# A change to a kernel

A Trainium2 kernel in raw Bass. Each change is traced through the code before it is run; then its result is given, and at the end why.

## The inputs

From the reference program:

~~~python
D_MODEL = 1024
BATCH = 1
SEQ = 512
DEPTH = 2
PLE_DIM = 256
N_EVEN = (DEPTH + 1) // 2
N_ODD = DEPTH // 2
RG_WIDTH = 512
RG_BLOCKS = 8
RG_BLOCK = RG_WIDTH // RG_BLOCKS
RG_CONV = 4
RG_C = 8.0
ML_HEADS = 4
ML_HEAD_DIM = 128
ML_WIDTH = ML_HEADS * ML_HEAD_DIM
ML_CONV = 4
ML_CHUNK = 64
HY_IN = 2 * RG_WIDTH + 4 * ML_WIDTH + 2 * ML_HEADS
HY_MIX = RG_WIDTH + ML_WIDTH
AT_HEADS = 16
AT_KV_HEADS = 4
AT_HEAD_DIM = 64
WINDOW = 128
ROPE_THETA = 10000.0
AT_QKV = (AT_HEADS + 2 * AT_KV_HEADS) * AT_HEAD_DIM
FF_DIM = 3 * D_MODEL
FF_CONV = 3
EPS = 1e-6
N_MIXERS = 4
MACARON_W = 0.5
D_FF = 2816
ROPE_BASE = 10000.0
REL_BUCKETS = 32
REL_MAX_DIST = 128
MLA_HEADS = 16
MLA_Q_RANK = 384
MLA_KV_RANK = 256
MLA_NOPE = 64
MLA_ROPE = 32
MLA_V = 64
MLA_Q_BLOCK = 128
RWKV_HEAD = 64
RWKV_HEADS = D_MODEL // RWKV_HEAD
RWKV_DECAY_LORA = 64
RWKV_A_LORA = 64
RWKV_GATE_LORA = 160
RWKV_GN_EPS = 64e-5
MOBA_HEADS = 16
MOBA_HEAD_DIM = D_MODEL // MOBA_HEADS
MOBA_BLOCK = 256
def setup_inputs(seed=0):
    out = dict(first_inputs(seed))
    for name, value in second_inputs(seed + 1).items():
        if name != "x":
            out[name + "_2"] = value
    return out
def setup_inputs(seed=0):
    import zlib
    import numpy as np
    out = dict(_drawn_inputs(seed))
    spreads = {}
    factors = {'norm_ple': 4.528,
     'rg_b_a': 8.0,
     'rg_b_x': 8.0,
     'ml_conv_b': 6.232,
     'at_q_norm': 8.0,
     'at_k_norm': 8.0,
     'at_sinks': 4.555,
     'ff_conv_b': 3.777,
     'mla_q_norm_2': 8.0,
     'mla_kv_norm_2': 4.984,
     'rwkv_wd1_2': 5.166,
     'rwkv_wd2_2': 4.75,
     'rwkv_a0_2': 4.839,
     'rwkv_gn_w_2': 12.382,
     'rwkv_gn_b_2': 29.003,
     'rwkv_k_k_2': 2.773,
     'rwkv_r_k_2': 3.326}
    for name, (base, spread) in spreads.items():
        noise = np.random.default_rng([zlib.crc32(name.encode()), seed]).standard_normal(out[name].shape)
        drawn = base * np.exp(spread * noise) if base else spread * noise
        out[name] = jnp.asarray(drawn.astype(out[name].dtype))
    for name, factor in factors.items():
        out[name] = (out[name] * factor).astype(out[name].dtype)
    return out
~~~

## The kernel

This version passes the check below. Parts that the changes do not touch are left out, as marked.

~~~python
from contextlib import ExitStack
import numpy as np
import concourse.bass as bass
from concourse import mybir
F32 = mybir.dt.float32
I32 = mybir.dt.int32
ALU = mybir.AluOpType
ACT = mybir.ActivationFunctionType
AX = mybir.AxisListType.X
P = 128
T = 512
NB = T // P
DB = 1024 // P
RING = 3
# ... lines 15 to 23 left out
def stage(name, products, smalls, blocks):
    STAGES.append((name, products, smalls, blocks))
def first_ffn(n):
    stage(f"norm{n}", 0, 0, 0)
    stage(f"up{n}", 0, 0, 2 * FF1 * DB)
    stage(f"down{n}", DB, 8, DB * FF1)
def second_ffn(n):
# ... lines 31 to 39 stand in the diff
first_ffn(1)
ple(2)
stage("norm3", 0, 0, 0)
stage("at_in", 12 + 4, 2 * 12, 12 * DB + 2 * DB)
stage("at", 32, 32 * 2, 0)
stage("at_out", DB, 0, DB * DB)
first_ffn(4)
ple(5)
second_ffn(6)
stage("norm7", 0, 0, 0)
stage("mla_in", 6, 3, 6 * DB)
stage("mla_q", 16, 16, 3 * 16)
stage("mla_k", 16, 0, 16)
stage("mla_v", 8, 0, 16)
stage("mla", 0, 0, 0)
stage("mla_out", DB, 0, DB * DB)
second_ffn(8)
second_ffn(9)
stage("norm10", 0, 0, 0)
stage("rw_in", 24 + 2 + 16 + 2, 8 + 32 + 8, 24 * DB + 2 * DB + 16 + 2 * DB)
stage("rw", 7 * 16, 8 * 16, 0)
stage("rw_g", 8 + 1, 16, 16)
stage("rw_out", DB, 0, DB * DB)
second_ffn(11)
stage("norm12", 0, 0, 0)
def starts():
    at, m, s, w = {}, 0, 0, 0
    for name, products, smalls, blocks in STAGES:
        at[name] = (m, s, w)
# ... lines 69 to 71 left out
AT = starts()
# ... lines 73 to 87 left out
def stream():
    tiles, place, skipped, plain = [], {}, 0, None
    for name, _, _, blocks in STAGES:
# ... lines 91 to 102 left out
        elif name == f"down{n}" and n in DOWNS:
# ... lines 104 to 107 left out
                                  [(8 * e, nk, w + skipped + (2 * q + e) * ff + k) for e in range(2)]))
            plain = None
        else:
# ... lines 111 to 116 stand in the diff
                if plain is None or plain == TILE:
                    tiles.append((None, []))
                    plain = 0
# ... lines 120 to 132 left out
STREAM, PLACE = stream()
TILE_OF = {what: n for n, (what, _) in enumerate(STREAM) if what}
QUARTER_TILES = {what: g for g, what in enumerate(TILE_OF)}
QUARTER_NAMES = list(TILE_OF)
# ... lines 137 to 147 left out
    return sum(what is None for what, _ in STREAM[:n + 1])
# ... lines 149 to 193 left out
    "rwkv_gn_w": 8, "rwkv_gn_b": 8, "c": 8, "inv_freq": 1, "eps": 1, "gn_eps": 1,
}
VAT, NV = {}, 0
# ... lines 197 to 209 stand in the diff
    c["ident"] = np.eye(P)
    c["ones"] = np.ones((P, P))
    c["halves"] = (i[:, None] // 64 == i[None, :] // 64) * 1.0
    turn = np.zeros((P, P))
    for j in range(P):
        turn[j + 32 if j % 64 < 32 else j - 32, j] = -1.0 if j % 64 < 32 else 1.0
    c["turn"] = turn
    turn = np.zeros((P, P))
    for j in range(64, 96):
        turn[j + 16 if j < 80 else j - 16, j] = -1.0 if j < 80 else 1.0
# ... lines 220 to 229 stand in the diff
    c["sel"] = sel.reshape(P, 512)
    k = np.arange(2 * P)
# ... lines 232 to 240 stand in the diff
        def sb(name, *shape):
            return ctx.enter_context(nc.sbuf_tensor(name, [P, *shape], F32))
        names = {}
        def S(name):
            if name not in names:
                names[name] = ctx.enter_context(nc.semaphore(name))
            return names[name]
        X = sb("residual", DB, T)
        H = sb("normed", DB, T)
        A = sb("area_a", 24, T)
        B = sb("area_b", 24, T)
        ring = sb("weight_ring", RING, TILE * P)
        TM = sb("temporary", 4, T)
        SQ = sb("squares", 2, T)
        RB = sb("rstd", T)
        PT = sb("per_layer_input", 2, T)
        D = sb("area_d", 10, T)
        RW = D[:, 0:5, :]
        V = sb("vector_columns", NV, 1)
        C = sb("constant_matrices", NC)
        MODS = sb("modulations", 144, 1)
        GS = sb("modulated_gains", 48, 1)
        SM = sb("small_columns", 96)
        SC = D[:, 5:8, :].rearrange("p a t -> p (a t)")
        SA = D[:, 8:10, :]
        bank = [ctx.enter_context(nc.psum_tensor(f"bank{b}", [P, T], F32)) for b in range(8)]
        def vec(name, j):
            return V[:, VAT[name] + j, :]
        def const(name, j=0, n=P):
            return C[:, CAT[name] + j * n:CAT[name] + (j + 1) * n]
        product_full, small_full = S("product_full"), S("small_full")
        product_done = [S(f"product_done{b}") for b in range(4)]
        small_done = [S(f"small_done{b}") for b in range(4)]
        def pbank(m):
            return bank[m % 4]
        def sbank(s):
            return bank[4 + s % 4]
        def full(eng, m):
            eng.wait_ge(product_full, m + 1)
        def done(eng, m):
            eng.wait_ge(product_done[m % 4], m // 4 + 1)
        def sfull(eng, s):
            eng.wait_ge(small_full, s + 1)
        def sdone(eng, s):
            eng.wait_ge(small_done[s % 4], s // 4 + 1)
        landed = [S(f"tile_landed{j}") for j in range(RING)]
        tile_used = S("tile_used")
        X_T = io["x"]
# ... lines 289 to 297 stand in the diff
        weight_sums = S("weight_sums")
        def part_is_full(eng, name, p, what):
            eng.wait_ge(part_full, PART[name, p, what] + 1)
        def part_is_taken(eng, name, p, what):
            eng.wait_ge(part_taken, TAKEN[name, p, what] + 1)
        def part_is_copied(eng, name, p, what):
            eng.wait_ge(part_copied, COPIED[name, p, what] + 1)
        def tile_landed(eng, n):
            eng.wait_ge(landed[n % RING], 16 * landings(n))
# ... lines 307 to 312 left out
        HALF = T // 2
        b_halves = B.rearrange("p a (e t) -> p (a e) t", t=HALF)
        tm_halves = TM.rearrange("p a (e t) -> p (a e) t", t=HALF)
        d_halves = D.rearrange("p a (e t) -> p (a e) t", t=HALF)
        half0, half1 = slice(0, HALF), slice(HALF, T)
# ... lines 318 to 328 left out
        def part_bank(what):
            return bank[PARTS.index(what)][:, half0]
        def x_updated(eng, n, k):
# ... lines 332 to 337 stand in the diff
            quartered = n and UPDATE[n].startswith("down") and int(UPDATE[n][4:]) in DOWNS
            return [k ^ 1 if quartered else k for k in range(DB)]
# ... lines 340 to 347 left out
        def ada_columns(g):
            return bank[7][:, 16:19]
# ... lines 350 to 419 left out
        def by_head(x):
            return x.rearrange("p (e t) -> p e t", t=P)
# ... lines 422 to 429 left out
        CARRY = SM[:, 0:32].rearrange("p (j c) -> p j c", c=NB)
        D32 = [TM[:, 0, :], TM[:, 2, :]]
        D32T = [TM[:, 1, :], TM[:, 3, :]]
        LOW_T = [D[:, 3, :], D[:, 4, :]]
        LOW32 = D[:, 2, :]
# ... lines 435 to 455 left out
        block = ctx.enter_context(nc.Block())
        @block.sync
# ... lines 458 to 464 stand in the diff
                for c in range(NB):
                    n = NB * g + c
                    sdone(sp, rw_in_small("low", 2 * n))
                    sdone(sp, rw_in_small("low", 2 * n + 1))
                    sp.dma_start(low_scratch[:, n * T:(n + 1) * T], staging(n)).then_inc(S(f"low_stored{n % 2}"), 16)
                for q in range(2):
                    sp.wait_ge(S(f"low_stored{q}"), 32 * (g + 1))
                if g == 2:
                    full(sp, rw_in("a2", 7))
                for b in range(4):
# ... lines 475 to 477 left out
                    sp.dma_start(small_blocks[g // 2][first:first + 16, :].rearrange("q (s t) -> q s t", t=32), source)\
                        .then_inc(S(f"blocks_gathered{g // 2}"), 16)
            def store_inverses(h):
                sp.wait_ge(S("inverted"), 2 * h + 2)
                sp.dma_start(inverse_scratch[h, 0], inverses[h]).then_inc(S("inverse_stored"), 16)
                sp.dma_start(inverse_scratch[h, 1], small_blocks[h]).then_inc(S("inverse_stored"), 16)
                sp.wait_ge(S("inverse_stored"), 32 * (h + 1))
            def load_step(i):
                c, g = STEPS[i]
                if i < 2:
                    sp.wait_ge(S("blocks_cleared"), 1)
                    for q in range(2):
                        sp.wait_ge(S(f"low_stored{q}"), 16 * 8)
                else:
                    sdone(sp, RW_SMALL["inv32_t", i - 2])
                    sfull(sp, RW_SMALL["low64", i - 2])
                for n, into in ((0, D32), (1, D32T)):
                    for b in range(4):
                        first = 32 * b + 16 * (g % 2) + 4 * c
                        source = inverse_scratch[g // 2, n, first:first + 4, :].rearrange("e (t s) -> t e s", s=32)
                        rows = slice(32 * b, 32 * b + 32)
                        sp.dma_start(by_head(into[i % 2])[rows, :, rows], source).then_inc(S(f"step_landed{i % 2}"), 16)
# ... lines 500 to 505 stand in the diff
                if n == rw_tile + 12:
                    store_low(2)
# ... lines 508 to 516 left out
                if n >= RING:
                    before = STREAM[n - RING][0]
                    if before is None:
                        sp.wait_ge(tile_used, plain_tiles(n - RING))
                    else:
                        part_is_full(sp, *before, "P4")
                for at, k, tile, place in pieces(n):
                    lower = n == rw_tile + 6 and at == 8
                    rows, of = (slice(64, P), slice(0, 64)) if lower else (slice(0, P), slice(0, P))
                    sp.dma_start(ring[rows, n % RING, at * P:(at + k) * P], tiles[tile][of, place * P:(place + k) * P])\
                        .then_inc(landed[n % RING], 16)
            for k in range(DB):
                sp.wait_ge(S("result_ready"), k + 1)
                sp.dma_start(io["out"][k * P:(k + 1) * P, :], H[:, k, :]).then_inc(S("result_stored"), 16)
            sp.wait_ge(S("result_stored"), 16 * DB)
        @block.gpsimd
        def _(po):
            po.dma_start(V[:, :, :], io["vectors"]).then_inc(S("vectors_landed"), 16)
            for k in range(DB):
                po.wait_ge(S(f"x_landed{k}"), 16)
            po.wait_ge(S("constants_landed"), 16)
            po.dma_start(B[:, 0:2, :], io["rg_blocks"]).then_inc(S("rg_blocks_landed"), 16)
            po.dma_start(RW[:, 0, :], io["v_bias"]).then_inc(S("v_bias_landed"), 16)
            po.dma_start(PT[:, :, :], io["p"][0]).then_inc(S("p0_landed"), 16)
            for h in range(4):
                for j in range(NB):
                    po.wait_ge(S("ml_exp"), 4 * h + j + 1)
                    w = B[:, 12 + 4 * (h % 2) + j, j * P:(j + 1) * P]
                    po.tensor_tensor(w, w, const("upto"), ALU.mult).then_inc(S("ml_masked"), 1)
# ... lines 546 to 563 left out
                    po.tensor_tensor(s4, w12, s2, ALU.subtract).then_inc(weight_sums, 1)
            full(po, AT["hy_out"][0] + DB - 1)
            weight_sums_of(1)
# ... lines 567 to 573 stand in the diff
                po.wait_ge(S("at_one_over"), v // 2 + 1)
                for e in range(2):
                    w = at_probs(v)[:, 256 * e + lo:256 * e + 256]
                    i = po.tensor_scalar(w, w, at_columns("one", v // 2)[:, 2 * (v % 2) + e:2 * (v % 2) + e + 1], None, ALU.mult)
                i.then_inc(S("at_probs"), 1)
            full(po, AT["at_out"][0] + DB - 1)
            weight_sums_of(4)
            full(po, AT["ple5"][0])
            weight_sums_of(6)
            x_updated(po, 7, 6)
            po.dma_start(B[:, 22:24, :], io["mla_tables"]).then_inc(S("mla_tables_landed"), 16)
            po.wait_ge(S("mla_key"), 1)
            po.tensor_copy(B[64:96, 0:16, :], B[64:96, 21:22, :].to_broadcast([32, 16, T]))\
# ... lines 587 to 592 left out
            full(po, AT["mla_out"][0])
            weight_sums_of(8)
            weight_sums_of(9)
            def invert(h, steps):
                low, x = small_blocks[h], inverses[h]
                if h == 0:
                    full(po, rw_in("k", 0))
# ... lines 600 to 606 left out
                for j in range(31):
                    below, upto = 31 - j, j + 1
# ... lines 609 to 639 left out
        def _(pe):
            at = {"m": 0, "s": 0, "w": 0, "free_inc": 0, "open": 0}
            def mm(out, lhsT, rhs, start, stop, inc=None):
                i = pe.matmul(out, lhsT, rhs, start=start, stop=stop)
                if inc is not None:
                    i.then_inc(inc, 1)
                elif at["free_inc"]:
                    i.then_inc(tile_used, at["free_inc"])
                    at["free_inc"] = 0
            def weight(n=1):
                w = at["w"]
                tile, b = PLACE[w]
                assert PLACE[w + n - 1] == (tile, b + n - 1)
                if b == 0:
                    at["free_inc"], at["open"] = at["free_inc"] + at["open"], 1
                    tile_landed(pe, tile)
                at["w"] = w + n
                return ring[:, tile % RING, b * P:(b + n) * P]
# ... lines 658 to 663 left out
            def small():
                s = at["s"]
                at["s"] += 1
                if s >= 4:
                    pe.wait_ge(small_done[s % 4], s // 4)
                return s
            def begin(name):
# ... lines 671 to 681 stand in the diff
                    if k == 5:
                        pe.wait_ge(S("squares_added"), 5 * (n + 1))
                    else:
                        if k == 6 and n == 9:
                            fill(bank[0], T, T)
                        pe.wait_ge(S("square_ready"), DB * n + k + 1)
# ... lines 688 to 694 stand in the diff
                    mm(norm_bank[:, t * P:(t + 1) * P], RSTD[:, t:t + 1].to_broadcast([P, P]), const("ident"), True, True,
                       S("rstd_spread") if t == NB - 1 else None)
                if 0 < n < 12:
                    fill(bank[0], *((T,) if n < 6 else (T, T, T) if n == 10 else (T, HALF)))
            def project(rhs, kb, ready, cols=P, rows=P):
                m = product()
                for k in range(kb):
                    ready(k)
                    mm(pbank(m)[0:cols, :], weight()[0:rows, 0:cols], rhs(k)[0:rows, :], k == 0, k == kb - 1,
                       product_full if k == kb - 1 else None)
                return m
            def normed(n):
                return lambda k: pe.wait_ge(S("normed_ready"), DB * n + k + 1)
            def settled(k):
                pass
            def token_major(rhs_of, kb, cols, ready):
                ms = []
                for k in range(kb):
                    ready(k)
                    w = weight(cols // P)
# ... lines 715 to 720 left out
            def columns(g):
                s = small()
                pe.wait_ge(S("ada_summed"), g + 1)
                for j in range(3):
                    mm(sbank(s)[:, j:j + 1], ada_sum(g)[:, j * P:(j + 1) * P], const("ones")[:, 0:1], True, True,
# ... lines 726 to 784 left out
            def down(n):
# ... lines 786 to 788 left out
                at_h = (ff // 2 + 1) * list(DOWNS).index(n)
# ... lines 790 to 804 left out
                                    c == len(parts) - 1, ready)
                at["w"] += DB * ff
# ... lines 807 to 817 stand in the diff
            w0 = AT["hy_in"][2]
            def filler(what, j):
                at["w"] = w0 + HY_PARTS[what][0] + DB * j
                project(h, DB, settled)
# ... lines 822 to 827 stand in the diff
                        for g in range(2):
                            s = small()
                            mm(sbank(s)[:, :], B[:, g, r * P:(r + 1) * P], B[:, 4 + r, :], True, True, small_full)
            at["w"] = w0 + HY_PARTS["gates"][0]
            mi, mf = product(), product()
            for k in range(DB):
                w = weight()
                mm(pbank(mi)[0:4, :], w[:, 0:4], h(k), k == 0, k == DB - 1, product_full if k == DB - 1 else None)
                mm(pbank(mf)[0:4, :], w[:, 4:8], h(k), k == 0, k == DB - 1, product_full if k == DB - 1 else None)
            def gate_columns():
                pe.wait_ge(S("gate_rows"), 2)
                s = small()
                for t in range(NB):
                    i = pe.transpose(sbank(s)[:, 4 * t:4 * t + 4], A[0:4, 20, t * P:(t + 1) * P], const("ident")[0:4, 0:4])
                i.then_inc(small_full, 1)
            def gate_row(row):
                for hd in range(4):
                    s = small()
                    mm(sbank(s)[:, :], C[0:4, CAT["sel"] + hd * P:CAT["sel"] + (hd + 1) * P],
# ... lines 847 to 900 left out
            for j in range(DB):
                project(y, DB, (lambda k: pe.wait_ge(S("y_rg"), k + 1) if k < 4 else pe.wait_ge(S("y_ml"), k - 3))
# ... lines 903 to 913 left out
            def turn(j):
# ... lines 915 to 1000 left out
            for j in range(17):
                if j < 16:
                    project(lambda k: B[:, 16 + k, :], 3,
                            (lambda k: pe.wait_ge(S("mla_normed"), k + 1)) if j == 0 else settled, cols=96)
# ... lines 1005 to 1070 left out
            w0 = AT["rw_in"][2]
            def rw_project(n, xs, rows, small_of):
                what = ("r", "k", "v", "w1", "a1", "g")[n]
                at["w"] = w0 + RW_PARTS[what][0]
                for j in range(rows):
                    project(xs, DB, (lambda k: pe.wait_ge(S("mixed"), mixed_with(what, k))) if j == 0 else settled)
# ... lines 1077 to 1256 left out
            def state(i):
# ... lines 1258 to 1260 left out
                halves = slice(0, 64), slice(64, P)
# ... lines 1262 to 1333 left out
            for j in range(DB):
                project(lambda k: B[:, k, :], DB,
                        (lambda k: done(pe, gn_gate(k))) if j == 0 else settled)
# ... lines 1337 to 1342 left out
        def _(act):
            count = {"n": 0}
            def a(out, in_, func, **kw):
                return act.activation(out, in_, func, **kw)
            def own(i):
                count["n"] += 1
                i.then_inc(S("scalar_step"), 1)
                act.wait_ge(S("scalar_step"), count["n"])
            def took(i, m):
                i.then_inc(product_done[m % 4], 1)
            def stook(i, s):
                i.then_inc(small_done[s % 4], 1)
            def square(n, i):
                k = x_order(n)[i]
                if n:
                    x_updated(act, n, k)
# ... lines 1359 to 1362 left out
                elif n:
                    act.wait_ge(S("norm_summed"), n)
# ... lines 1365 to 1376 stand in the diff
                    a(H[:, k, :], H[:, k, :], ACT.Identity, bias=MODS[:, 24 * (n - 6) + k, :]).then_inc(S("normed_ready"), 1)
            def ada_load(g):
# ... lines 1379 to 1382 left out
                act.dma_start(w[:, 0:k * P], io["weights"][b // TILE][:, b % TILE * P:]).then_inc(ada_landed[g % 2], 16)
                act.dma_start(w[:, k * P:24 * P], io["weights"][b // TILE + 1][:, 0:(24 - k) * P])\
                    .then_inc(ada_landed[g % 2], 16)
            def up_gelu(n, layer):
# ... lines 1387 to 1392 left out
                for p in range(FF1):
# ... lines 1394 to 1403 left out
                    for g in groups_done(p):
                        ada_load(GROUPS * layer + g + 2)
# ... lines 1406 to 1425 stand in the diff
            act.wait_ge(S("lambda_one_plus"), 1)
            a(SM[:, 12:16], SM[:, 8:12], ACT.Ln).then_inc(S("lambda_log"), 1)
            m0 = AT["hy_in"][0]
            def conv_input(j):
                full(act, m0 + j)
                if j >= 4:
                    act.wait_ge(S("conv_done"), j - 3)
                took(a(TM[:, j % 4, :], pbank(m0 + j)[:, :], ACT.Identity, bias=vec("hy_b", (j if j < 4 else j + 4))), m0 + j)
            for j in range(6):
                conv_input(j)
            for j in range(4):
                for g, name in enumerate(("rg_b_a", "rg_b_x")):
                    s = hy_small("rg", 2 * j + g)
                    sfull(act, s)
                    stook(a(B[:, 8 + 4 * g + j, :], sbank(s)[:, :], ACT.Sigmoid, bias=vec(name, j)), s)
            conv_input(6)
            act.wait_ge(S("log_a"), 4)
            a(B[:, 0:4, :], B[:, 8:12, :], ACT.Exp, scale=-1.0).then_inc(S("rg_a"), 1)
# ... lines 1444 to 1447 left out
            a(B[:, 16:20, :], B[:, 16:20, :], ACT.Sqrt, scale=2.0).then_inc(S("rg_root"), 1)
            act.wait_ge(S("conv_done"), 12)
            a(A[:, 0:8, :], A[:, 0:8, :], ACT.Silu).then_inc(S("qk_ready"), 1)
            for j in range(2):
                m = hy_in("gates", j)
                full(act, m)
                took(a(A[0:4, 20 + j, :], pbank(m)[0:4, :], ACT.Identity, bias=V[0:4, VAT["hy_b"] + 24 + j, :]), m)
            done(act, hy_in("gates", 1))
# ... lines 1456 to 1526 left out
            m0 = AT["at_in"][0]
            for j in range(12):
# ... lines 1529 to 1533 left out
                a(SQ[:, j % 2, :], TM[:, j % 2, :], ACT.Square).then_inc(S("at_square"), 1)
# ... lines 1535 to 1586 left out
            m0, s0 = AT["mla_in"][:2]
# ... lines 1588 to 1600 left out
            m0 = AT["mla_q"][0]
# ... lines 1602 to 1604 left out
            m0 = AT["mla_k"][0]
# ... lines 1606 to 1608 left out
            scale = float(96 ** -0.5)
# ... lines 1610 to 1647 left out
            a(KEY_NORM, KEY_NORM, ACT.Sqrt).then_inc(S("key_root"), 1)
# ... lines 1649 to 1738 left out
        def _(dve):
# ... lines 1740 to 1743 left out
            def own(i):
                count["n"] += 1
                i.then_inc(S("vector_step"), 1)
                dve.wait_ge(S("vector_step"), count["n"])
            def took(i, m):
                i.then_inc(product_done[m % 4], 1)
            def stook(i, s):
                i.then_inc(small_done[s % 4], 1)
            def norm(n, gain, shift=None, out=None, between=None):
                dve.wait_ge(S("norm_root"), n + 1)
                dve.reciprocal(RSTD, ROOT).then_inc(S("rstd_ready"), 1)
                dve.wait_ge(S("rstd_spread"), n + 1)
                for k in range(DB):
                    i = stt(H[:, k, :], X[:, k, :], gain(k), norm_bank[:, :], ALU.mult, ALU.mult)
                    if shift is not None and k:
                        i.then_inc(S("normed_scaled"), 1)
                        if between is not None:
                            between(k - 1)
                        continue
                    if shift is not None:
                        own(i)
                        i = ts(H[:, k, :], H[:, k, :], shift(k), None, ALU.add)
                    i.then_inc(out or S("normed_ready"), 1)
# ... lines 1767 to 1805 left out
            def up_gelu(n, layer):
                name, done_taps = f"up{n}", FF1 * layer
                w = lambda tap, j: V[:, j + (VAT["ff_conv_w"] + layer * 3 * FF1 + tap * FF1), :]
                def taps(p):
# ... lines 1810 to 1812 left out
                    stt(GATE[:, 2:], z[:, 0:T - 2], w(0, p), GATE[:, 2:], ALU.mult, ALU.add).then_inc(S("taps_added"), 1)
# ... lines 1814 to 1848 left out
            def add(name):
                m0 = AT[name][0]
                groups = {"down1": 16, "down4": GROUPS + 16}
                for k in range(DB):
# ... lines 1853 to 1855 left out
                    full(dve, m0 + k)
                    took(tt(X[:, k, :], X[:, k, :], pbank(m0 + k)[:, :], ALU.add), m0 + k)
                    if name in groups:
# ... lines 1859 to 1878 stand in the diff
            dve.wait_ge(S("scalar_step"), 2)
            e, u, lg = SM[:, 4:8], SM[:, 8:12], SM[:, 12:16]
            ts(u, e, 1.0, None, ALU.add).then_inc(S("lambda_one_plus"), 1)
            dve.wait_ge(S("lambda_one_plus"), 1)
            own(ts(SM[:, 16:20], u, -1.0, None, ALU.add))
            own(ts(SM[:, 20:24], SM[:, 16:20], 0.0, None, ALU.is_equal))
            own(tt(SM[:, 16:20], SM[:, 16:20], SM[:, 20:24], ALU.add))
            own(dve.reciprocal(SM[:, 16:20], SM[:, 16:20]))
            dve.wait_ge(S("lambda_log"), 1)
            own(tt(lg, lg, SM[:, 20:24], ALU.add))
            own(tt(lg, lg, SM[:, 16:20], ALU.mult))
            own(tt(lg, lg, e, ALU.mult))
            lam = V[:, VAT["rg_lambda"]:VAT["rg_lambda"] + 4, 0]
            own(ts(SM[:, 24:28], lam, -1.0, 0.0, ALU.mult, ALU.max))
            own(tt(lg, lg, SM[:, 24:28], ALU.add))
            own(ts(lg, lg, RG_C, None, ALU.mult))
            m0 = AT["hy_in"][0]
            def conv(j):
                raw = TM[:, j % 4, :]
# ... lines 1898 to 1900 left out
                done(dve, m0 + j)
                own(ts(out, raw, w(3), b, ALU.mult, ALU.add))
                own(stt(out[:, 1:], raw[:, 0:T - 1], w(2), out[:, 1:], ALU.mult, ALU.add))
                own(stt(out[:, 2:], raw[:, 0:T - 2], w(1), out[:, 2:], ALU.mult, ALU.add))
                stt(out[:, 3:], raw[:, 0:T - 3], w(0), out[:, 3:], ALU.mult, ALU.add).then_inc(S("conv_done"), 1)
            for j in range(6):
                conv(j)
            for j in range(4):
                sdone(dve, hy_small("rg", 2 * j))
                ts(B[:, 8 + j, :], B[:, 8 + j, :], SM[:, 12 + j:13 + j], None, ALU.mult).then_inc(S("log_a"), 1)
# ... lines 1911 to 1928 left out
            i_, f, g, ones = A[0:4, 20, :], A[0:4, 21, :], A[0:4, 22, :], A[0:4, 23, :]
# ... lines 1930 to 1937 left out
            ts(ones, f, -1.0, None, ALU.mult).then_inc(S("gate_rows"), 1)
# ... lines 1939 to 1970 left out
            def gated(hd):
# ... lines 1972 to 1976 left out
                tt(B[:, hd, :], TM[:, 2, :], A[:, 8 + hd, :], ALU.mult).then_inc(S("y_ml"), 1)
# ... lines 1978 to 2024 left out
            m0 = AT["at_in"][0]
            for j in range(12 + 1):
# ... lines 2027 to 2032 left out
                if j >= 1:
# ... lines 2034 to 2039 left out
                    tt(A[:, b, :], A[:, b, :], TM[:, 2 + b % 2, :], ALU.add).then_inc(S("at_rotated"), 1)
# ... lines 2041 to 2048 left out
            for w in range(16 + LAG + 1):
                if w < 16:
# ... lines 2051 to 2053 left out
                    for half in range(2):
# ... lines 2055 to 2060 left out
                        band = C[:, CAT["band"] + lo:CAT["band"] + 256].unsqueeze(1).to_broadcast([P, 2, 256 - lo])
# ... lines 2062 to 2170 left out
            def add_gated(name, sub):
                m0 = AT[name][0]
# ... lines 2173 to 2181 left out
            m0, s0 = AT["mla_in"][:2]
# ... lines 2183 to 2193 left out
            stook(tt(TM[64:96, 2, :], sbank(s0 + 2)[64:96, :], sin, ALU.mult), s0 + 2)
            own(tt(kr, kr, cos, ALU.mult))
            sdone(dve, s0 + 2)
            tt(kr, kr, TM[64:96, 2, :], ALU.add).then_inc(S("mla_key"), 1)
            s0 = AT["mla_q"][1]
            for j in range(16):
                q, t = A[64:96, j, :], TM[64:96, 2 + j % 2, :]
# ... lines 2201 to 2203 left out
                stook(tt(t, sbank(s0 + j)[64:96, :], sin, ALU.mult), s0 + j)
# ... lines 2205 to 2207 left out
            m0 = AT["mla_v"][0]
            for half in range(2):
                for t in range(NB):
                    m = m0 + 4 * half + t
                    full(dve, m)
                    took(dve.tensor_copy(A[:, 16 + 2 * t + half, :], pbank(m)[:, :]), m)
            scale = float(96 ** -0.5)
            for w in range(8 * NB + MLAG + 1):
                if w < 8 * NB:
                    n, most = w % NB, mla_columns("max", w)
                    for half in range(2):
                        u = 2 * w + half
# ... lines 2220 to 2226 stand in the diff
                if 1 <= w <= 8 * NB:
                    dve.wait_ge(S("mla_exp"), 2 * w)
                    dve.reciprocal(mla_columns("one", w - 1), mla_columns("sum", w - 1)).then_inc(S("mla_one_over"), 1)
# ... lines 2230 to 2241 left out
            own(ts(SM[:, 0:48], mu, -1.0, 1.0, ALU.mult, ALU.add))
            def mix(n, k, b):
                own(ts(b, H[:, k, :], SM[:, 8 * n + k:8 * n + k + 1], None, ALU.mult))
                stt(b[:, 1:], H[:, k, 0:T - 1], vec("rwkv_mu", 8 * n + k), b[:, 1:], ALU.mult, ALU.add)\
# ... lines 2246 to 2253 left out
            for j in range(DB):
                done(dve, rw_in("k", j))
# ... lines 2256 to 2275 left out
                    i = dve.tensor_tensor_scan(d[:, c, :], const("ones"), d[:, c, :], 0.0, ALU.mult, ALU.add)
# ... lines 2277 to 2285 left out
            def scaled(j):
# ... lines 2287 to 2292 left out
                tt(B[:, 8 + j, :], B[:, 8 + j, :], TM[:, j % 2, :], ALU.mult).then_inc(S("rw_scaled"), 1)
# ... lines 2294 to 2302 left out
            dve.memset(TM[:, :, :], 0.0).then_inc(S("blocks_cleared"), 1)
# ... lines 2304 to 2308 left out
            def bonus(j):
                s = rw_in_small("bonus", j)
                sfull(dve, s)
                stook(tt(B[:, 16 + j, :], sbank(s)[:, :], A[:, 16 + j, :], ALU.mult), s)
            for j in range(DB):
                m = rw_in("r", j)
                full(dve, m)
                i = tt(A[:, j, :], pbank(m)[:, :], B[:, 16 + j, :], ALU.mult)
                took(i, m)
                done(dve, m)
# ... lines 2319 to 2324 left out
            def each(m):
                return m.unsqueeze(1).to_broadcast([P, 4, P])
# ... lines 2327 to 2333 stand in the diff
                stook(tt(D64, by_head(D32[i % 2])[0:64, :, 0:64], sbank(s)[0:64, 0:256].rearrange("p (e t) -> p e t", t=64),
                         ALU.add), s)
                s = RW_SMALL["inv32_t", i]
                sfull(dve, s)
                stook(tt(INVERSE_T[i % 2], D32T[i % 2], sbank(s)[:, :], ALU.add), s)
            def inverse64(i):
                s = RW_SMALL["inv64_t", i]
                sfull(dve, s)
                stook(dve.tensor_copy(by_head(INVERSE_T[i % 2])[0:64, :, 64:128],
                                      sbank(s)[0:64, 0:256].rearrange("p (e t) -> p e t", t=64)), s)
            def to_z(i):
                for half in range(2):
                    m = RW_PRODUCT[f"to_z{half}", i]
                    full(dve, m)
                    took(tt(by_head(VALUES_TO_Z[i % 2])[:, 2 * half:2 * half + 2, :], by_head(pbank(m)[:, 0:256]),
                            const("before_t").unsqueeze(1).to_broadcast([P, 2, P]), ALU.mult), m)
            def to_y(i):
                for half in range(2):
                    m = RW_PRODUCT[f"to_y{half}", i]
                    full(dve, m)
                    took(tt(by_head(TO_Y[i % 2][half]), by_head(pbank(m)[:, :]), each(const("upto")), ALU.mult), m)
# ... lines 2355 to 2394 left out
            for j in range(DB):
# ... lines 2396 to 2399 left out
                dve.memset(SM[:, 61:62], 0.0).then_inc(S("gn_centred"), 1)
# ... lines 2401 to 2423 left out
def _gate_up(w, half):
    order = np.arange(2 * half).reshape(2, half // P, P).transpose(1, 0, 2).reshape(-1)
    return _blocks(w[:, order])
def _weights(i):
    hy, at = i["hy_w_in"][0], i["at_w_qkv"][0]
# ... lines 2429 to 2432 left out
        own = np.concatenate([_gate_up(i["ff_w_up"][l], 3072), _blocks(i["ff_w_down"][l])]).reshape(24, 24, P, P)
        return [np.stack([own, ada[24 * l:24 * l + 24]], axis=1).reshape(-1, P, P)]
    def ple(l):
# ... lines 2436 to 2492 left out
    return np.concatenate([v[n] for n in VECTORS], axis=1)[:, :, None].astype(np.float32, copy=False)
# ... lines 2494 to 2501 left out
def kernel(**inputs):
# ... lines 2503 to 2522 left out
    io = {}
    for name, a in arrays.items():
        dt = I32 if name == "positions" else F32
        io[name] = nc.dram_tensor(f"in_{name}_dram", a.shape, dt, kind="ExternalInput").ap()
    io["out"] = nc.dram_tensor("out_dram", (1024, T), F32, kind="ExternalOutput").ap()
# ... lines 2528 to 2530 left out
~~~

## The check

Each version is built for the chip and then run in the instruction-level simulator with its race detector on. The run must end, and the outputs must be finite and agree with the reference within bounds. A version can fail by a data race, a semaphore race, a deadlock, NaN or inf, wrong values, a read of memory that it has not written, or a refusal by the build. The simulator fills memory that was never written with NaN and refuses most reads of bytes that still belong to an earlier tile.

## Change 1, to the kernel above

~~~diff
--- before.py
+++ after.py
@@ -31,9 +31,12 @@
     stage(f"norm{n}", 0, 0, 0)
     stage(f"up{n}", 0, 0, 2 * FF2 * DB)
     stage(f"down{n}", 0, 0, DB * FF2)
+AHEAD = 3
+PLE_BLOCKS = [10 * j + 8 + k for j in range(AHEAD) for k in range(2)] + [10 * j + k for j in range(AHEAD) for k in range(8)] \
+    + list(range(10 * AHEAD, 80))
 def ple(n):
     stage(f"norm{n}", 0, 0, 0)
-    stage(f"ple{n}", 2 * DB, 0, DB * (DB + 2))
+    stage(f"ple{n}", 2 * DB - AHEAD, 0, DB * (DB + 2))
 stage("norm0", 0, 0, 0)
 stage("hy_in", 12 + 2 + 4 + 4 + 4, 8 + 1 + 8 + 4 * 7, 12 * DB + 8 * DB + 8 + 4 * DB)
 stage("hy_out", DB, 0, DB * DB)
@@ -111,6 +114,8 @@
             order = range(blocks)
             if name == "hy_in":
                 order = [b for first, n_blocks in HY_PARTS.values() for b in range(first, first + n_blocks)]
+            if name == f"ple{n}":
+                order = PLE_BLOCKS
             if name == "rw_in":
                 order = [b for first, n_blocks in RW_PARTS.values() for b in range(first, first + n_blocks)]
             for b in order:
@@ -197,13 +202,13 @@
 for _name, _n in VECTORS.items():
     VAT[_name] = NV
     NV += _n
-CONSTS = {"ident": 128, "ones": 128, "halves": 128, "turn": 128, "turn_mla": 128, "upto": 128,
-          "before_t": 128, "before": 128, "level": 7 * 128, "level0_t": 128, "sel": 512,
-          "band": 256, "causal": 512, "pick": 4 * NB}
+CONSTS = {"ident": 128, "pick": 4 * NB, "ones": 128, "halves": 128, "turn": 128, "turn_mla": 128, "upto": 128,
+          "before_t": 128, "level5": 128, "sel": 512, "band": 256, "causal": 128}
 CAT, NC = {}, 0
 for _name, _n in CONSTS.items():
     CAT[_name] = NC
     NC += _n
+EARLY = CAT["ones"]
 def constants():
     c = {}
     i = np.arange(P)
@@ -220,10 +225,7 @@
     c["turn_mla"] = turn
     c["upto"] = (i[:, None] <= i[None, :]) * 1.0
     c["before_t"] = (i[:, None] < i[None, :]) * 1.0
-    c["before"] = (i[:, None] > i[None, :]) * 1.0
-    c["level"] = np.concatenate([((i[:, None] >> n) % 2 == 1) * ((i[None, :] >> n) == (i[:, None] >> n) - 1)
-                                 for n in range(7)], axis=1) * 1.0
-    c["level0_t"] = c["level"][:, :P].T
+    c["level5"] = ((i[:, None] >> 5) % 2 == 1) * ((i[None, :] >> 5) == (i[:, None] >> 5) - 1) * 1.0
     sel = np.zeros((P, 4, P))
     for h in range(4):
         sel[h, h, :] = 1.0
@@ -232,9 +234,7 @@
     band = (k[None, :] > i[:, None]) & (k[None, :] <= i[:, None] + P)
     c["band"] = np.where(band, 0.0, -1e30)
     c["pick"] = np.broadcast_to(np.eye(NB).reshape(1, 4 * NB), (P, 4 * NB))
-    causal = np.zeros((P, 512))
-    causal[:, 384:] = np.where(i[None, :] <= i[:, None], 0.0, -1e30)
-    c["causal"] = causal
+    c["causal"] = np.where(i[None, :] <= i[:, None], 0.0, -1e30)
     return np.concatenate([c[n] for n in CONSTS], axis=1).astype(np.float32)
 def build(nc, io):
     with ExitStack() as ctx:
@@ -289,9 +289,9 @@
         UPDATE = {1: "hy_out", 2: "down1", 3: "ple2", 4: "at_out", 5: "down4", 6: "ple5", 7: "down6",
                   8: "mla_out", 9: "down8", 10: "down9", 11: "rw_out", 12: "down11"}
         def update(n, k):
-            m = AT[UPDATE[n]][0]
-            name = UPDATE[n]
-            return m + (2 * k + 1 if name.startswith("ple") else k)
+            return AT[UPDATE[n]][0] + k
+        def ple_gate(n, j):
+            return AT[f"ple{n}"][0] + (j if j < AHEAD else 2 * j - AHEAD)
         norm_bank = bank[7]
         ROOT, RSTD = SM[:, 88:92], SM[:, 92:96]
         part_full, part_taken, part_copied = S("part_full"), S("part_taken"), S("part_copied")
@@ -332,6 +332,8 @@
             name = UPDATE[n]
             if name.startswith("down") and int(name[4:]) in DOWNS:
                 part_is_taken(eng, name, k // 2, "P4" if k % 2 else "P3")
+            elif name.startswith("ple"):
+                eng.wait_ge(S("ple_added"), DB * (n // 6) + k + 1)
             else:
                 done(eng, update(n, k))
         def x_order(n):
@@ -458,7 +460,7 @@
         def _(sp):
             for k in range(DB):
                 sp.dma_start(X[:, k, :], X_T[k * P:(k + 1) * P, :]).then_inc(S(f"x_landed{k}"), 16)
-            sp.dma_start(C[:, :], io["constants"]).then_inc(S("constants_landed"), 16)
+            sp.dma_start(C[:, 0:EARLY], io["constants"][:, 0:EARLY]).then_inc(S("first_constants_landed"), 16)
             tiles = io["weights"]
             rw_tile = PLACE[AT["rw_in"][2] + RW_PARTS["k"][0]][0]
             def store_low(g):
@@ -500,6 +502,8 @@
                 n = NB * g + c
                 sp.dma_start(LOW_T[i % 2], low_scratch[:, n * T:(n + 1) * T]).then_inc(S(f"step_landed{i % 2}"), 16)
             for n, (_, _) in enumerate(STREAM):
+                if n == 2:
+                    sp.dma_start(C[:, EARLY:], io["constants"][:, EARLY:]).then_inc(S("constants_landed"), 16)
                 if n == rw_tile + 11:
                     store_low(0)
                     store_low(1)
@@ -567,7 +571,7 @@
             po.wait_ge(S("ada_summed"), GROUPS)
             po.dma_start(B[:, 2, :].bitcast(I32), io["positions"]).then_inc(S("positions_landed"), 16)
             for k in range(DB):
-                done(po, update(3, k))
+                x_updated(po, 3, k)
             po.dma_start(PT[:, :, :], io["p"][1]).then_inc(S("p1_landed"), 16)
             for v in range(32):
                 lo = 0 if v >= 8 else P
@@ -671,11 +675,20 @@
                 assert (at["m"], at["s"], at["w"]) == AT[name], (name, at, AT[name])
             def fill(out, *widths):
                 for n in widths:
-                    pe.matmul(out[:, 0:n], const("ident"), C[:, CAT["level"]:CAT["level"] + n], start=True, stop=True)
+                    pe.matmul(out[:, 0:n], const("ident"), C[:, CAT["sel"]:CAT["sel"] + n], start=True, stop=True)
+            def ple_ahead(n, j):
+                pe.wait_ge(S(f"p{n // 3}_landed"), 16)
+                pass
+                at["w"] = AT[f"ple{n}"][2] + 10 * j + 8
+                for k in range(2):
+                    mm(bank[4 + j][:, :], weight(), PT[:, k, :], k == 0, k == 1, S("ple_projected") if k else None)
             def norm_sum(n):
                 begin(f"norm{n}")
                 if at["s"] >= 4:
                     pe.wait_ge(small_done[3], at["s"] // 4)
+                if n in (2, 5):
+                    ple_ahead(n, 0)
+                    ple_ahead(n, 1)
                 if n in (3, 6):
                     fill(norm_bank, T, T)
                 for k, x in ((5, RB[:, :]), (6, SQ[:, 0, :]), (7, SQ[:, 1, :])):
@@ -688,7 +701,10 @@
                     for t in range(NB):
                         mm(norm_bank[:, 0:NB], x[:, t * P:(t + 1) * P], const("pick", t, NB), k == 5 and t == 0,
                            k == 7 and t == NB - 1, S("norm_summed") if k == 7 and t == NB - 1 else None)
-                if 0 < n < 12:
+                if n in (2, 5):
+                    ple_ahead(n, 2)
+                    at["w"] = AT[f"ple{n}"][2]
+                elif 0 < n < 12:
                     fill(bank[0], HALF)
                 pe.wait_ge(S("rstd_ready"), n + 1)
                 for t in range(NB):
@@ -807,11 +823,17 @@
             def ple(n):
                 norm_sum(n)
                 begin(f"ple{n}")
+                w0 = at["w"]
                 for j in range(DB):
+                    at["w"] = w0 + 10 * j
                     project(lambda k: H[:, k, :], DB, normed(n) if j == 0 else settled)
-                    project(lambda k: PT[:, k, :], 2,
-                            (lambda k: pe.wait_ge(S(f"p{n // 3}_landed"), 16)) if j == 0 else settled)
-            pe.wait_ge(S("constants_landed"), 16)
+                    if j >= AHEAD:
+                        project(lambda k: PT[:, k, :], 2, settled)
+                at["w"] = w0 + 10 * DB
+            pe.wait_ge(S("x_landed0"), 16)
+            for _ in range(5):
+                pe.matmul(bank[0][:, :], X[:, 0, 0:P], X[:, 0, :], start=True, stop=True)
+            pe.wait_ge(S("first_constants_landed"), 16)
             norm_sum(0)
             begin("hy_in")
             h = lambda k: H[:, k, :]
@@ -822,6 +844,7 @@
             for j in range(12):
                 project(h, DB, normed(0) if j == 0 else settled)
                 if j == 5:
+                    pe.wait_ge(S("constants_landed"), 16)
                     pe.wait_ge(S("rg_blocks_landed"), 16)
                     for r in range(4):
                         pe.wait_ge(S("conv_done"), r + 1)
@@ -1365,12 +1388,14 @@
                 a(SQ[:, i % 2, :], X[:, k, :], ACT.Square).then_inc(S("square_ready"), 1)
             def norm(n, first=0):
                 for i in range(first, DB):
-                    if i == 6:
+                    if i == 6 and n:
                         a(ROOT[:, 0:1], vec("eps", 0), ACT.Sqrt)
                     square(n, i)
                     if n in (2, 5) and i < 6:
                         ada_load(GROUPS * (n // 5) + 18 + i)
                 act.wait_ge(S("norm_summed"), n + 1)
+                if n == 0:
+                    act.wait_ge(S("vectors_landed"), 16)
                 a(ROOT, norm_bank[:, 0:NB], ACT.Sqrt, scale=1 / 1024, bias=vec("eps", 0)).then_inc(S("norm_root"), 1)
                 for k in range(1, DB if 6 <= n < 12 else 0):
                     act.wait_ge(S("normed_scaled"), (DB - 1) * (n - 6) + k)
@@ -1406,20 +1431,20 @@
                     a(GATE, z_of(p), ACT.Identity, scale=w(p), bias=b(p)).then_inc(S("tap_ready"), 1)
                 gelu(FF1 - 1)
             def ple(n, between=None):
-                m0 = AT[f"ple{n}"][0]
                 for j in range(DB):
                     if j == 4 and between:
                         between()
-                    m = m0 + 2 * j
+                    m = ple_gate(n, j)
                     full(act, m)
                     if j >= 2:
-                        done(act, m - 3)
+                        x_updated(act, n + 1, j - 2)
                     took(a(TM[:, j % 2, :], pbank(m)[:, :], ACT.Sigmoid), m)
                     if j >= 2:
                         square(n + 1, j - 2)
-            act.wait_ge(S("vectors_landed"), 16)
+            act.wait_ge(S("x_landed0"), 16)
+            a(SM[:, 62:63], X[:, 0, 0:1], ACT.Sqrt, scale=0.0)
+            norm(0)
             a(SM[:, 80:88], V[:, VAT["c"]:VAT["c"] + 8, 0], ACT.Silu).then_inc(S("c_act"), 1)
-            norm(0)
             lam = V[:, VAT["rg_lambda"]:VAT["rg_lambda"] + 4, 0]
             own(a(SM[:, 0:4], lam, ACT.Abs))
             own(a(SM[:, 4:8], SM[:, 0:4], ACT.Exp, scale=-1.0))
@@ -1859,20 +1884,24 @@
                         columns(groups[name] + k)
                     add_square({"hy_out": 1, "down1": 2, "at_out": 4, "down4": 5}[name], k - 1)
             def ple(n, between={}):
-                m0 = AT[f"ple{n}"][0]
                 for j in range(DB):
                     if j in between:
                         between[j]()
-                    m = m0 + 2 * j
+                    m = ple_gate(n, j)
                     done(dve, m)
-                    full(dve, m + 1)
-                    own(tt(TM[:, 2 + j % 2, :], TM[:, j % 2, :], pbank(m + 1)[:, :], ALU.mult))
-                    took(tt(X[:, j, :], X[:, j, :], TM[:, 2 + j % 2, :], ALU.add), m + 1)
+                    if j < AHEAD:
+                        dve.wait_ge(S("ple_projected"), AHEAD * (n // 3) + j + 1)
+                        own(tt(TM[:, 2 + j % 2, :], TM[:, j % 2, :], bank[4 + j][:, :], ALU.mult))
+                    else:
+                        full(dve, m + 1)
+                        took(tt(TM[:, 2 + j % 2, :], TM[:, j % 2, :], pbank(m + 1)[:, :], ALU.mult), m + 1)
+                        done(dve, m + 1)
+                    tt(X[:, j, :], X[:, j, :], TM[:, 2 + j % 2, :], ALU.add).then_inc(S("ple_added"), 1)
                     add_square(n + 1, j - 3)
                 add_square(n + 1, 5)
-            dve.wait_ge(S("vectors_landed"), 16)
             for i in range(1, 6):
                 add_square(0, i)
+            dve.wait_ge(S("vectors_landed"), 16)
             for k in range(DB):
                 dve.wait_ge(S(f"x_landed{k}"), 16)
             norm(0, lambda k: vec("norm_mix", k))
@@ -2220,7 +2249,7 @@
                         scores = mla_scores(u)[:, 0:(n + 1) * P]
                         own_keys = scores[:, n * P:(n + 1) * P]
                         dve.wait_ge(S("mla_scored"), u + 1)
-                        own(tt(own_keys, own_keys, C[:, CAT["causal"] + 384:CAT["causal"] + 512], ALU.add))
+                        own(tt(own_keys, own_keys, const("causal"), ALU.add))
                         i = dve.tensor_reduce(most[:, half:half + 1], scores, AX, ALU.max)
                         own(i)
                     ts(most, most, -scale, None, ALU.mult).then_inc(S("mla_minus_max"), 1)
@@ -2327,7 +2356,7 @@
             def low32(i):
                 s = RW_SMALL["low32", i]
                 sfull(dve, s)
-                stook(tt(by_head(LOW32), by_head(sbank(s)[:, :]), each(const("level", 5)), ALU.mult), s)
+                stook(tt(by_head(LOW32), by_head(sbank(s)[:, :]), each(const("level5")), ALU.mult), s)
             def inverse32(i):
                 s = RW_SMALL["inv32", i]
                 sfull(dve, s)
~~~

### Trace

1. Hunks in order.
- `ple` stage: 13 products instead of 16, still 80 blocks. `stream` takes `PLE_BLOCKS`.
- Constants: reordered and shrunk, and loaded in two DMAs split at `EARLY`.
- `update`/`ple_gate`/`x_updated`: new product numbering and a semaphore `ple_added`.
- sync: the late constants go out at stream entry n == 2. gpsimd: the p1 wait becomes `x_updated`.
- PE: `fill` reads `sel`. `ple_ahead` writes banks 4, 5 and 6. `ple` skips three projections. There are five matmuls into bank 0 and a later `constants_landed` wait.
- ACT: `vectors_landed` moves, there is a dummy Sqrt into SM[:, 62:63], and `norm(0)` comes before `c_act`.
- DVE: `ple` reads banks 4..6 for j < 3 and increments `ple_added`. The `vectors_landed` wait moves. `causal` and `level5` are renamed.

2. Block list. 6 blocks (8,9,18,19,28,29), then 24 (0..7, 10..17, 20..27), then 30..79, give 80 = 8*10. PE consumption: `ple_ahead` takes w0+10j+8 and +9 for j = 0,1,2. The gates then take w0+10j+0..7, and from j = 3 each gate is followed by 10j+8 and 10j+9. That is stream order. After `ple_ahead(n, 2)`, `at["w"] = AT[f"ple{n}"][2]` satisfies the assert in `begin`, and the loop ends with w0+80. Consistent.

3. Product numbers. Gate j is m0+j for j = 0,1,2. After that it is 2j-3: j=3 gives 3 (projection 4), j=4 gives 5 (6), j=7 gives 11 (12). The total is 13 = 2*DB - AHEAD, and the PE issues in that order.

4. Tile release. `mm` with an increment skips `free_inc`, but the first matmul of each `ple_ahead` pair carries none, and the sums that follow also have increment-free matmuls. The release of a tile is at most postponed by a matmul or two, so the ring does not lock.

5. Constants. EARLY = 128 + 16 = 144 covers `ident` and `pick`, which is all that `norm_sum(0)` reads, since fills need n > 0. The second DMA is issued at n == 2, before any ring wait (n >= 3), so it depends on nothing. The PE waits `constants_landed` at j == 5, before the block matmuls and `sel`; gpsimd already waits for it. `fill` reads at most 512 columns of `sel`, which is 512 wide. `const("causal")` is 128 wide with j=0, and `level5` matches old level 5. Readers of `before` or `level` in left-out lines are not shown.

6. Start-up. The five matmuls read X[:, 0] after `x_landed0` and write bank 0. Product 0 later overwrites it from the same in-order engine, and nobody reads the warm-up result. ACT's dummy Sqrt reads X after the same wait. `eps` is read only after ACT's `vectors_landed` wait, because `i == 6 and n` suppresses the earlier read. Does `norm(0)` need `c_act`? It needs `norm_summed`, which needs squares from ACT and DVE; no printed line there asks for `c_act`.

7. DVE and ACT in `ple`. `ple_added` reaches 8 after ple2 and 16 after ple5. `DB * (n // 6) + k + 1` gives k+1 for n=3 and 8+k+1 for n=6. ACT at j waits x_updated(n+1, j-2), so ple_added >= j-1. That covers DVE's read of TM[:, j%2] at trip j-2. On DVE, `own` or `done(dve, m + 1)` orders the multiply before the add. `ple_projected` reaches 3 and then 6, and the waits are 3*(n//3)+j+1: 1,2,3 and 4,5,6. All match.

8. Banks 4, 5 and 6 in `ple_ahead`. Question: are their earlier readers finished? `sbank(s)` is bank[4 + s % 4]. Smalls before norm2: hy_in 8+1+8+28 = 45, hy_out 0, down1 8, giving s = 53. The last four are s=49 in bank 5, s=50 in bank 6, s=51 in bank 7 and s=52 in bank 4.
The waits before the first write are `pe.wait_ge(small_done[3], at["s"] // 4)`, that is small_done[3] >= 13, and `pe.wait_ge(S(f"p{n // 3}_landed"), 16)`; then comes a bare `pass`, and then the tile's landing.
small_done[3] = 13 means s=3,7,...,51 are released, so s=51 is released. DVE takes smalls in order, so s=49 and s=50 are finished too, which clears banks 5 and 6. Release of s=52 would be small_done[0] >= 14, and no line asks for it.

9. Who reads s=52? On DVE, `add("down1")` runs, for each k, `took(tt(X..., pbank(m0 + k)...))` and then `columns(groups[name] + k)`. The last of these, k=7, reads bank 4 after the add of product 7. The PE side `columns(g)` writes three columns of `sbank(s)`. The interleaving inside `down` is left out, but `begin` forces all eight smalls to be issued by norm2.
Hand run: s=51 is released at k=6. DVE waits for product 7, adds 512 columns, then reads s=52 from bank 4. After its small matmuls for s=52 the PE enters `norm_sum(2)`. small_done[3] is already 13 and p0 landed long ago. `ple_ahead(2, 0)` therefore starts `mm(bank[4][:, :], ..., start=True)` over all 512 columns, 0..2 included.

10. Can another wait hold it? `squares_added` and `square_ready` are awaited only after `ple_ahead(n, 0)` and `(n, 1)`. The tile's landing depends on ring space, not on DVE's read of bank 4. p0 was loaded at the beginning. So DVE's read and the PE's write of bank 4 are unordered. The PSUM page of the Trainium skill describes a TensorE write beside a VectorE read in one bank and quadrant as a collision that the chip does not arbitrate.

11. norm5: 53 + 24 + 64 + 8 = 149, so the last small is s=148, again in bank 4, while the wait covers s=147. The p1 wait is for ple2's updates and does not help. The same gap occurs a second time.

12. Later uses of banks 4..6: at_in's first small is s=53 in bank 5. By then norm3 has needed squares of X after DVE's `ple` reads, so those are ordered.

13. Weighing. Numbering, streaming and the constants split hold. The gap is bank 4: `ple_ahead(2, 0)` is not ordered after DVE's read of small 52. It can also corrupt the last modulation columns, but the race detector should meet the unordered pair first. The forecast is a data race on PSUM bank 4 at norm2.

Verdict before the run: it fails with a data race (chance of passing: 5 in 100).

### Result

The version failed with a data race.

~~~text
PsumBankConflict: PSUM bank conflict (core 0): DVE READ(bank4) and the earlier PE WRITE(bank4) both use PSUM bank 4, partitions 0-31, and nothing orders them: the earlier instruction is PE instruction #1321 and engine DVE is only synchronized with PE instructions through #1319.
Prior Instruction I-5025 :  PE Matmult out=[dt.float32@bank4_set:[[512, 128], [1, 512]]] in=[dt.float32@per_layer_input_set+512:[[1024, 128], [1, 512]], dt.float32@weight_ring_set+4224:[[6144, 128], [1, 128]]] start_tensor_calc=False stop_tensor_calc=True tile_size=(128, 128) tile_position=(0, 0)  update:S[ple_projected]++1
Current Instruction I-19856 : DVE TensorTensor wait:S[small_full]>=53 out=[dt.float32@modulations_set+69:[[144, 128], [1, 3]]] in=[dt.float32@bank4_set:[[512, 128], [1, 3]], dt.float32@vector_columns_set+477:[[680, 128], [1, 3]]] op=AluOpType.add  update:S[small_done0]++1
~~~

## Trying a fix

Steps 8 and 9 found it. PE #1321 writes bank4 and increments ple_projected; DVE I-19856, after small_full>=53, reads small 52. A repair needs small_done[0] >= 14, or 38 at norm5 (step 11). Waiting inside ple_ahead covers banks 4 to 6 both times.

~~~diff
--- before.py
+++ after.py
@@ -679,5 +679,5 @@
             def ple_ahead(n, j):
                 pe.wait_ge(S(f"p{n // 3}_landed"), 16)
-                pass
+                pe.wait_ge(small_done[j], (at["s"] - j + 3) // 4)
                 at["w"] = AT[f"ple{n}"][2] + 10 * j + 8
                 for k in range(2):
~~~

At 53 smalls the waits are 14, 13 and 13; at 149 they are 38, 37 and 37, exactly the releases that banks 4, 5 and 6 get. DVE reaches the last release without needing anything from ple_ahead, so no deadlock should follow. A miscount would hang the PE. A second race in left-out code remains possible, but the printed counts agree, so passing is likely. Chance of passing: 90 in 100.

The patched version passed the check.

The run confirms the missing order at bank 4 on norm2 and, having gone on, met no fault at norm5; it was in the simulator, and the patched version was not run on a chip. The patch cures the fault. It gives up the overlap of `ple_ahead(n, 0)` with the DVE's read of the last small. "A miscount would hang the PE" holds for a count too high; one too low would leave the race. Only the wait for `j` = 0 adds the missing order: by step 8 the `small_done[3]` wait already covers banks 5 and 6. A wait on `small_done[0]` for the same count could also stand in `norm_sum`, beside the `small_done[3]` wait; that form was not run.

## Why change 1 failed

The deciding rule comes from the message and from the Trainium skill's PSUM page: accesses by two engines to one bank and quadrant need ordering. Before the change, `small()` waited on its own bank's `small_done`, and the `ple` projections used `pbank`, banks 0 to 3. A chip could be harmed (not run): a collision error, or modulation columns already overwritten.

The trace in hindsight. The forecast was right, and by the real cause. Steps 8 and 9 decided it, and they hold; so do the recounted sums 45 + 8 = 53 and 53 + 24 + 64 + 8 = 149.

Step 9 left open the interleaving inside `down`; the message confirms the DVE reader of small 52. Step 11 named a second instance at norm5, which the failing run did not reach; the same repair line covers it. The doubt about left-out readers of `before` or `level` in step 5 is settled for the build and simulator by the patched version, which keeps that hunk.

To carry over. When a matmul is moved ahead into PSUM banks that a rotating allocator owns, compute for each bank the last small issued there and check that the PE's write is ordered after that small's reader. A wait on the bank's own release count gives this order. A wait on a neighbouring bank's count gives it for smalls that the same engine reads before the one it counts, as for banks 5 and 6 here, and not for a later small.
